# A change to a kernel

A Trainium2 kernel in Tile for eight cores. Each change is traced through the code before it is run; then its result is given, and at the end why.

## The inputs

From the reference program:

~~~python
D_MODEL = 1024
BATCH = 1
SEQ = 1024
DEPTH = 1
CHUNK = 64
Q_BLOCK = 128
EPS = 1e-6
DIFF_HEADS = 8
DIFF_DH = 64
DIFF_W = DIFF_HEADS * 2 * DIFF_DH
CH_HEADS = 8
CH_DH = 64
CH_W = CH_HEADS * CH_DH
CH_LEFT = 8
REL_CLIP = 128
PEER_HEADS = 8
PEER_NKEYS = 128
PEER_NEXP = PEER_NKEYS * PEER_NKEYS
PEER_DKEY = 128
PEER_TOPK = 16
PEER_BLOCK = 128
IN_SIZES = (DIFF_W, DIFF_W, DIFF_W, CH_W, CH_W, CH_W, D_MODEL, D_MODEL)
IN_COLS = sum(IN_SIZES)
IN_SPLITS = tuple(int(s) for s in np.cumsum(IN_SIZES)[:-1])
kernel_name = "hybrid_diffattn_chunkattn_peer"
_drawn_inputs = setup_float32
def setup_float32(seed: int = 0) -> dict:
    key = jax.random.key(0)
    ks = jax.random.split(key, 20)
    n = jax.random.normal
    f32 = jnp.float32
    L, D = DEPTH, D_MODEL
    return {
        "x": n(ks[0], (BATCH, SEQ, D), f32),
        "norm1_w": 1.0 + 0.02 * n(ks[1], (L, D), f32),
        "w_in": n(ks[2], (L, D, IN_COLS), f32) * D ** -0.5,
        "b_gate": 0.01 * n(ks[3], (L, 2 * D), f32),
        "diff_lq1": 0.1 * n(ks[4], (L, DIFF_DH), f32),
        "diff_lk1": 0.1 * n(ks[5], (L, DIFF_DH), f32),
        "diff_lq2": 0.1 * n(ks[6], (L, DIFF_DH), f32),
        "diff_lk2": 0.1 * n(ks[7], (L, DIFF_DH), f32),
        "diff_subln_w": 1.0 + 0.02 * n(ks[8], (L, 2 * DIFF_DH), f32),
        "chunk_rel_bias": 0.1 * n(ks[9], (L, CH_HEADS, 2 * REL_CLIP + 1), f32),
        "w_branch_diff": n(ks[10], (L, DIFF_W, D), f32) * DIFF_W ** -0.5,
        "w_branch_chunk": n(ks[11], (L, CH_W, D), f32) * CH_W ** -0.5,
        "w_out": n(ks[12], (L, D, D), f32) * D ** -0.5,
        "norm2_w": 1.0 + 0.02 * n(ks[13], (L, D), f32),
        "peer_wq": n(ks[14], (L, D, PEER_HEADS * PEER_DKEY), f32) * D ** -0.5,
        "peer_keys": n(ks[15], (L, PEER_HEADS, 2, PEER_NKEYS, PEER_DKEY // 2), f32) * (PEER_DKEY // 2) ** -0.5,
        "peer_u": n(ks[16], (L, PEER_NEXP, D), f32) * D ** -0.5,
        "peer_v": n(ks[17], (L, PEER_NEXP, D), f32) * D ** -0.5,
        "final_norm_w": 1.0 + 0.02 * n(ks[18], (D,), f32),
    }
def setup_float32(seed=0):
    import zlib
    import numpy as np
    out = dict(_drawn_inputs(seed))
    spreads = {}
    factors = {'norm1_w': 3.607,
     'b_gate': 8.0,
     'diff_lk1': 4.352,
     'diff_lq2': 4.58,
     'diff_subln_w': 6.741,
     'chunk_rel_bias': 8.0,
     'norm2_w': 8.0,
     'peer_wq': 4.093,
     'peer_keys': 4.087,
     'peer_u': 4.519,
     'peer_v': 4.069,
     'final_norm_w': 2.907}
    for name, (base, spread) in spreads.items():
        noise = np.random.default_rng([zlib.crc32(name.encode()), seed]).standard_normal(out[name].shape)
        drawn = base * np.exp(spread * noise) if base else spread * noise
        out[name] = __import__('jax').numpy.asarray(drawn.astype(out[name].dtype))
    for name, factor in factors.items():
        out[name] = (out[name] * factor).astype(out[name].dtype)
    return out
def setup_inputs():
    return {k: jnp.asarray(v).astype(jnp.bfloat16) for k, v in setup_float32(0).items()}
~~~

## The kernel

This version passes the check below. Parts that the changes do not touch are left out, as marked.

~~~python
import numpy as np
import ml_dtypes
import concourse.bass as bass
from concourse import mybir
DT = mybir.dt
BF, F16, F32, I32 = DT.bfloat16, DT.float16, DT.float32, DT.int32
ALU = mybir.AluOpType
AF = mybir.ActivationFunctionType
AX = mybir.AxisListType
GROUPS = [list(range(8))]
NEG = -1e30
EPS = 1e-6
LAM_INIT = 0.2
def input_shard_spec():
    return {}
def _tables():
    k = np.arange(1024)
    pos = np.zeros((8, 2, 1024), np.float32)
    cor = np.zeros((8, 128, 128), np.float32)
    q = np.arange(128)[:, None]
    kk = np.arange(128)[None, :]
    for h in range(8):
        sl = 2.0 ** -(h + 1)
        pos[h, 0] = sl * (k // 32 * 32)
        pos[h, 1] = sl * (k % 32)
        cor[h] = np.where(kk // 64 > q // 64, NEG, np.where(kk > q, -2.0 * sl * (kk - q), 0.0))
    m4 = np.where((q >= 64) & (kk < 64), NEG, 0.0)
    m0 = np.where((q < 64) & (kk >= 64), NEG, 0.0)
    msk = np.stack([m4, m0], 1)
    b = lambda a: np.ascontiguousarray(a.astype(ml_dtypes.bfloat16))
    return b(pos), b(cor), b(msk)
BIG = [
    ('uT', 32, (0, 5)),
    ('wbd', 16, (0.6, 2)),
    ('x2A0', 8, (1.6, 5)),
    ('Gr3', 8, (4, 6)),
    ('Gr2', 8, (4, 6)),
    ('Wg', 32, (0, 2)),
    ('Gr0', 8, (4, 6)),
    ('hg0', 4, (3, 6)),
    ('Gs1', 8, (4, 5)),
    ('hg1', 4, (3, 6)),
    ('x2A1', 8, (1.6, 5)),
    ('wbc', 8, (0.6, 2)),
    ('ioX', 4, (3, 4.9)),
    ('V2', 8, (4, 6)),
    ('Gs0', 8, (4, 5)),
    ('wot', 16, (0.6, 2)),
    ('sk', 8, (3, 3.9)),
    ('xT', 16, (0, 0.5)),
    ('hR', 4, (1.6, 3.9)),
    ('X', 16, (0, 0)),
    ('hg3', 4, (3, 6)),
    ('hg7', 4, (3, 6)),
    ('Bt_0', 4, (4, 4.9)),
    ('V3', 8, (4, 6)),
    ('wq', 16, (0.6, 3)),
    ('V0', 8, (4, 6)),
    ('Gr1', 8, (4, 6)),
    ('ofd', 4, (0.4, 1)),
    ('Whi', 6, (0, 0.5)),
    ('V1', 8, (4, 6)),
    ('xw', 4, (0.6, 1.5)),
    ('KBD', 4, (0.6, 3)),
    ('eq0', 4, (3, 3.9)),
    ('hg2', 4, (3, 6)),
    ('h1T', 4, (2, 3)),
    ('osd', 2, (0.4, 2)),
    ('eq1', 4, (3, 3.9)),
    ('Wraw', 6, (0, 0)),
    ('qc1', 2, (0, 1)),
    ('At_1', 4, (4, 4.9)),
    ('rsb', 4, (0, 0.5)),
    ('hg6', 4, (3, 6)),
    ('k1_1', 2, (0, 1)),
    ('ya1', 2.03125, (5.5, 6)),
    ('hg5', 4, (3, 6)),
    ('Vt', 3, (0, 1)),
    ('q2_0', 2, (0, 1)),
    ('k2_1', 2, (0, 1)),
    ('hRt', 4, (3, 6)),
    ('h1w', 4, (2, 2)),
    ('q2_1', 2, (0, 1)),
    ('p_0', 2, (0.4, 1)),
    ('q1_1', 2, (0, 1)),
    ('Or6', 2, (5.5, 6)),
    ('Wvr', 3, (0, 0)),
    ('ya5', 2.03125, (5.5, 6)),
    ('junk', 2, (0, 6)),
    ('Wlo', 6, (0, 0.5)),
    ('At_0', 4, (4, 4.9)),
    ('xoT', 2, (0, 2)),
    ('qcl', 2, (0, 1)),
    ('yo_2', 2, (6, 6)),
    ('Ob_1', 2, (6, 6)),
    ('Ob_2', 2, (6, 6)),
    ('pT_0', 2, (0.4, 1)),
    ('Wv', 3, (0, 0.5)),
    ('Or7', 2, (5.5, 6)),
    ('ya2', 2.03125, (5.5, 6)),
    ('Bt_1', 4, (4, 4.9)),
    ('x2T', 2, (2, 3)),
    ('pT_1', 2, (0.4, 1)),
    ('k1_0', 2, (0, 1)),
    ('qT', 2, (3, 3)),
    ('tf_0', 2, (0, 0.5)),
    ('keyr', 2, (0, 2)),
    ('h1h', 2, (2, 3)),
    ('ioA', 4, (3, 3.9)),
    ('Or2', 2, (5.5, 6)),
    ('k2_0', 2, (0, 1)),
    ('gt', 4, (0.6, 2)),
    ('m1_0', 2, (2, 2)),
    ('ya6', 2.03125, (5.5, 6)),
    ('hg4', 4, (3, 6)),
    ('Or0', 2, (5.5, 6)),
    ('q1_0', 2, (0, 1)),
    ('xgT', 2, (0.6, 2)),
    ('yo_1', 2, (6, 6)),
    ('m2_0', 2, (2, 2)),
    ('ya0', 2.03125, (5.5, 6)),
    ('ya4', 2.03125, (5.5, 6)),
    ('p_1', 2, (0.4, 1)),
    ('odT', 2, (2, 2)),
    ('tf_1', 2, (0, 0.5)),
    ('mgT', 2, (2, 2)),
    ('wfb', 2, (4, 6)),
    ('kc1', 2, (0, 1)),
    ('yo_0', 2, (6, 6)),
    ('m1_1', 2, (2, 2)),
    ('sq', 2, (2, 2)),
    ('m2_1', 2, (2, 2)),
    ('Or4', 2, (5.5, 6)),
    ('ya7', 2.03125, (5.5, 6)),
    ('ya3', 2.03125, (5.5, 6)),
    ('Or3', 2, (5.5, 6)),
    ('Or1', 2, (5.5, 6)),
    ('Or5', 2, (5.5, 6)),
    ('ord', 2, (0.6, 2)),
    ('Ob_0', 2, (6, 6)),
    ('xo', 2, (0, 0)),
]
PAIRS = [(a, b) for a in range(16) for b in range(16 // (a + 1))]
def kernel(tc, ins, outs):
    nc = tc.nc
    pid = nc.partition_id()
    x, w_in = ins["x"][0], ins["w_in"][0]
    out = outs[0][0]
    pos_np, cor_np, msk_np = _tables()
# ... lines 150 to 152 left out
    tab = np.array([(a << 4) | b for a, b in PAIRS], np.int32)
    tab_d = nc.inline_tensor(np.ascontiguousarray(np.broadcast_to(tab, (128, 50))), name="c_tab")
    tn_d = nc.dram_tensor("toep", [128, 768], BF)
    LIMIT = 207 * 1024
    with tc.sbuf_pool(name="mem", bufs=1) as mem, tc.psum_pool(name="ps", bufs=1) as pp:
        placed = []
        reserved = {}
        def find(size, ph):
            off = 0
            for lo, hi, p in sorted(placed):
                if p[0] <= ph[1] and ph[0] <= p[1] and lo < off + size and off < hi:
                    off = hi
            assert off + size <= LIMIT, (off, size, ph)
            placed.append((off, off + size, ph))
            return off
        for nm, kb, ph in BIG:
            reserved[nm] = find(int(kb * 1024), ph)
        def T(shape, dtype, name, ph):
            size = int(np.prod(shape[1:])) * (2 if dtype in (BF, F16) else 4)
            size = (size + 31) // 32 * 32
            off = reserved[name] if name in reserved else find(size, ph)
            return mem.tile(list(shape), dtype, name=name, offset=off)
        rots = {}
        def R(shape, dtype, name, bufs, ph):
            if name not in rots:
                rots[name] = [0, [T(shape, dtype, f"{name}_{i}", ph) for i in range(bufs)]]
            rots[name][0] += 1
            return rots[name][1][rots[name][0] % bufs]
        def ps2(name="s2"):
            return pp.tile([128, 1024], F32, name=name, tag="s2", bufs=2)
        def ps1(shape=(128, 512), dtype=F32, name="t1"):
            return pp.tile(list(shape), dtype, name=name, tag="t1", bufs=3)
        def psf(shape=(128, 512), dtype=F32, name="f"):
            return pp.tile(list(shape), dtype, name=name, tag="f", bufs=1)
        uT = T([128, 8, 2048], BF, "uT", (0, 5))
        Wg = T([128, 8, 2048], BF, "Wg", (0, 2))
        X = T([128, 8, 1024], BF, "X", (0, 0))
        xT = T([128, 8, 1024], BF, "xT", (0, 0.5))
        Wraw = T([128, 8, 384], BF, "Wraw", (0, 0))
        Whi = T([128, 8, 384], BF, "Whi", (0, 0.5))
        Wlo = T([128, 8, 384], BF, "Wlo", (0, 0.5))
        QK = {}
        for nm in (["q1_0", "q2_0", "k1_0", "k2_0", "q1_1", "q2_1", "k1_1", "k2_1", "qc1", "qcl", "kc1"]):
            QK[nm] = T([128, 1024], BF, nm, (0, 1))
        Wvr = T([128, 8, 192], BF, "Wvr", (0, 0))
        Wv = T([128, 8, 192], F16, "Wv", (0, 0.5))
        Vt = T([128, 8, 192], F16, "Vt", (0, 1))
        junk = T([128, 1024], BF, "junk", (0, 6))
# ... lines 201 to 207 left out
        nc.vector.tensor_scalar(out=idb[:], in0=iof[:], scalar1=iop[:], scalar2=None, op0=ALU.is_equal)
        idh = T([128, 128], F16, "idh", (0, 6))
        nc.vector.tensor_copy(out=idh[:], in_=idb[:])
        idf = T([128, 128], F32, "idf", (0, 6))
        nc.vector.tensor_copy(out=idf[:], in_=idb[:])
        onef = T([128, 128], F32, "onef", (0, 1.5))
        nc.gpsimd.memset(onef[:], 1.0)
        oneb = T([128, 128], BF, "oneb", (0, 2))
        nc.gpsimd.memset(oneb[:], 1.0)
        qs2 = T([128, 1], F32, "qs2", (0, 1))
        nc.gpsimd.memset(qs2[0:64, :], 0.125)
        nc.gpsimd.memset(qs2[64:128, :], 1.0)
        mhalf = T([128, 16], F32, "mhalf", (0, 6))
        nc.gpsimd.memset(mhalf[:], -0.5)
        wv3 = w_in.rearrange("(a p) c -> p a c", p=128)
        n1r = T([8, 128], BF, "n1r", (0, 0))
        nc.sync.dma_start(out=n1r[:], in_=ins["norm1_w"][0].rearrange("(a p) -> a p", p=128))
        def load_w(j):
            c0, wd = [(0, 128), (1024, 128), (3072, 64), (3584, 64)][j]
            d0 = [0, 128, 256, 320][j]
            nc.sync.dma_start(out=Wraw[:, :, d0:d0 + wd], in_=wv3[:, :, bass.ds(pid * wd + c0, wd)])
        def load_x(i):
            nc.sync.dma_start(out=X[:, i, :], in_=x[i * 128:(i + 1) * 128, :])
        def load_xT(t0, t1):
            nc.sync.dma_start_transpose(out=xT[:, :, t0:t1], in_=x[t0:t1, :])
        load_w(0)
        load_xT(0, 256)
        load_xT(256, 512)
        load_w(1)
        load_w(2)
        load_w(3)
        for i in range(4):
            load_x(i)
        load_xT(512, 1024)
        nc.sync.dma_start(out=Wvr[:, :, 0:128], in_=wv3[:, :, bass.ds(pid * 128 + 2048, 128)])
        nc.sync.dma_start(out=Wvr[:, :, 128:192], in_=wv3[:, :, bass.ds(pid * 64 + 4096, 64)])
        for i in range(4, 8):
            load_x(i)
        relr = T([128, 257], BF, "relr", (0, 1))
        nc.sync.dma_start(out=relr[:], in_=ins["chunk_rel_bias"][0][bass.ds(pid, 1), :].broadcast_to([128, 257]))
        posf = pos_d[:].rearrange("h r k -> (h r) k")
        for nm, p0 in (("k2_0", 64), ("k2_1", 0)):
            nc.gpsimd.memset(QK[nm][p0:p0 + 64, :], 0.0)
        for nm, p0 in (("q2_0", 64), ("q2_1", 0)):
            nc.gpsimd.memset(QK[nm][p0:p0 + 64, :], 1.0)
        for nm, p0 in (("k2_0", 64), ("k2_1", 0)):
            nc.sync.dma_start(out=QK[nm][p0:p0 + 2, :], in_=posf[bass.ds(pid * 2, 2), :])
# ... lines 255 to 268 left out
        xo = T([128, 1024], BF, "xo", (0, 0))
        nc.sync.dma_start(out=xo[:], in_=x[bass.ds(pid * 128, 128), :])
        xoT = T([128, 8, 128], BF, "xoT", (0, 2))
        nc.sync.dma_start_transpose(out=xoT[:], in_=x[bass.ds(pid * 128, 128), :])
        BT = T([128, 5, 128], BF, "BT", (0, 1))
# ... lines 274 to 287 left out
        keyr = T([128, 8, 2, 64], BF, "keyr", (0, 2))
        nc.sync.dma_start(out=keyr[:], in_=ins["peer_keys"][0].rearrange("h f n d -> n h f d"))
        def rsqrt_mean(dst, ss, n, tmp):
            nc.vector.tensor_scalar(out=tmp, in0=ss, scalar1=1.0 / n, scalar2=EPS, op0=ALU.mult, op1=ALU.add)
            nc.gpsimd.tensor_tensor(out=dst, in0=tmp, in1=mhalf[:, 0:dst.shape[1]], op=ALU.pow)
# ... lines 293 to 296 left out
        ss = T([128, 9], F32, "ss", (0, 2))
        rs = T([128, 9], F32, "rs", (0, 2))
        rt = T([128, 9], F32, "rt", (0, 0))
        rsb = T([128, 1024], F32, "rsb", (0, 0.5))
        def split_w(col):
            cs = slice(col * 128, (col + 1) * 128)
            for d in range(8):
                nc.scalar.activation(out=Whi[:, d, cs], in_=Wraw[:, d, cs], func=AF.Copy, scale=w1c[:, d:d + 1])
                nc.vector.scalar_tensor_tensor(out=Wlo[:, d, cs], in0=Wraw[:, d, cs], scalar=w1c[:, d:d + 1], in1=Whi[:, d, cs],
                                               op0=ALU.mult, op1=ALU.subtract)
        def square_x(i):
            nc.scalar.activation(out=junk[:], in_=X[:, i, :], func=AF.Square, accum_out=ss[:, i:i + 1])
        def spread_rs(hf):
            sl = slice(hf * 4, hf * 4 + 4)
            rsqrt_mean(rs[:, sl], ss[:, sl], 1024.0, rt[:, sl])
            rp = ps2("rp")[:, 0:512]
            for i in range(4):
                dg = R([128, 128], F32, "dg", 2, (0, 0))
                nc.vector.tensor_scalar(out=dg[:], in0=idf[:], scalar1=rs[:, hf * 4 + i:hf * 4 + i + 1], scalar2=None, op0=ALU.mult)
                nc.tensor.matmul(rp[:, i * 128:(i + 1) * 128], lhsT=onef[:], rhs=dg[:], start=True, stop=True)
            nc.scalar.copy(out=rsb[:, hf * 512:(hf + 1) * 512], in_=rp)
        L, H = slice(0, 64), slice(64, 128)
        def project(col, hf, ps):
            store_qk(col, hf, project_mm(col, hf, ps))
        def project_mm(col, hf, ps):
            sl = slice(hf * 512, (hf + 1) * 512)
            pq = ps(name="pq")
            step = 256 if col == 0 and hf == 0 else 512
            for t0 in range(0, 512, step):
                for d in range(8):
                    for k, W in enumerate((Whi, Wlo)):
                        nc.tensor.matmul(pq[:, t0:t0 + step], lhsT=W[:, d, col * 128:(col + 1) * 128], rhs=xT[:, d, hf * 512 + t0:hf * 512 + t0 + step],
                                         start=(d == 0 and k == 0), stop=(d == 7 and k == 1))
            return pq
        def store_qk(col, hf, pq):
            sl = slice(hf * 512, (hf + 1) * 512)
            tf = R([128, 512], F32, "tf", 2, (0, 0.5))
            sc = (0.125, None, qs2[:, 0:1])[col]
            if sc is None:
                nc.vector.tensor_tensor(out=tf[:], in0=pq[:], in1=rsb[:, sl], op=ALU.mult)
            else:
                nc.vector.scalar_tensor_tensor(out=tf[:], in0=pq[:], scalar=sc, in1=rsb[:, sl], op0=ALU.mult, op1=ALU.mult)
            if col == 0:
                for j, (nat, oth) in enumerate(((L, H), (H, L))):
                    a, b = QK[f"q1_{j}"], QK[f"q2_{j}"]
                    nc.scalar.copy(out=a[nat, sl], in_=tf[nat, :])
                    (nc.gpsimd if hf else nc.vector).tensor_tensor(out=b[nat, sl], in0=tf[nat, :], in1=a[nat, sl], op=ALU.subtract)
                    nc.vector.tensor_copy(out=a[oth, sl], in_=a[nat, sl])
            elif col == 1:
                for j, (nat, oth) in enumerate(((L, H), (H, L))):
                    a, b = QK[f"k1_{j}"], QK[f"k2_{j}"]
                    nc.scalar.copy(out=a[nat, sl], in_=tf[nat, :])
                    nc.vector.tensor_copy(out=b[nat, sl], in_=a[nat, sl])
                    nc.vector.tensor_tensor(out=a[oth, sl], in0=tf[nat, :], in1=a[nat, sl], op=ALU.subtract)
            else:
                qc1, qcl, kc1 = QK["qc1"], QK["qcl"], QK["kc1"]
                nc.scalar.copy(out=qc1[L, sl], in_=tf[L, :])
                (nc.gpsimd if hf else nc.vector).tensor_tensor(out=qcl[L, sl], in0=tf[L, :], in1=qc1[L, sl], op=ALU.subtract)
                nc.vector.tensor_copy(out=qc1[H, sl], in_=qc1[L, sl])
                kh = R([128, 512], BF, "kh", 2, (0, 0.5))
                nc.scalar.copy(out=kh[H, :], in_=tf[H, :])
                nc.vector.tensor_copy(out=kc1[L, sl], in_=kh[H, :])
                (nc.gpsimd if hf else nc.vector).tensor_tensor(out=kc1[H, sl], in0=tf[H, :], in1=kh[H, :], op=ALU.subtract)
        def values(i, ps):
            pv = ps([128, 192], F32, "pv")
            for d in range(8):
                nc.tensor.matmul(pv[:], lhsT=xT[:, d, i * 128:(i + 1) * 128], rhs=Wv[:, d, :], start=d == 0, stop=d == 7)
            nc.vector.tensor_scalar(out=Vt[:, i, :], in0=pv[:], scalar1=rs[:, i:i + 1], scalar2=None, op0=ALU.mult)
        with tc.manual_schedule(engines={mybir.EngineType.PE, mybir.EngineType.Activation, mybir.EngineType.DVE, mybir.EngineType.Pool}):
            split_w(0)
            split_w(1)
            split_w(2)
            for i in range(4):
                square_x(i)
            pqs = [project_mm(col, 0, ps1) for col in range(3)]
            spread_rs(0)
            for col in range(3):
                store_qk(col, 0, pqs[col])
            for d in range(8):
                nc.gpsimd.tensor_scalar(out=Wv[:, d, :], in0=Wvr[:, d, :], scalar1=w1c[:, d:d + 1], scalar2=None, op0=ALU.mult)
            for i in range(4):
                values(i, ps1)
        for i in range(4, 8):
            square_x(i)
        nc.scalar.activation(out=junk[:], in_=xo[:], func=AF.Square, accum_out=ss[:, 8:9])
        spread_rs(1)
        rsqrt_mean(rs[:, 8:9], ss[:, 8:9], 1024.0, rt[:, 8:9])
        lp = T([128, 2, 64], F32, "lp", (0, 1))
        ld = T([128, 2], F32, "ld", (0, 1))
        lam = T([128, 1], F32, "lam", (0, 1))
        for i in range(2):
            nc.vector.tensor_tensor(out=lp[:, i, :], in0=lamv[:, 2 * i, :], in1=lamv[:, 2 * i + 1, :], op=ALU.mult)
        nc.vector.reduce_sum(out=ld[:], in_=lp[:], axis=AX.X)
        le = T([128, 2], F32, "le", (0, 1))
        nc.scalar.activation(out=le[:], in_=ld[:], func=AF.Exp)
        nc.vector.tensor_tensor(out=lam[:], in0=le[:, 1:2], in1=le[:, 0:1], op=ALU.subtract)
        nc.vector.tensor_scalar(out=lam[:], in0=lam[:], scalar1=-LAM_INIT, scalar2=None, op0=ALU.add)
        cc = relr[:, 256:257]
        nc.vector.tensor_tensor(out=BT[:, 4, :], in0=T0[:], in1=msk[:, 1, :], op=ALU.add)
        nc.vector.tensor_tensor(out=BT[:, 0, :], in0=msk[:, 0, :], in1=cc.broadcast_to([128, 128]), op=ALU.add)
        nc.vector.tensor_copy(out=BT[:, 1:3, :], in_=cc.unsqueeze(2).broadcast_to([128, 2, 128]))
        cp = ps1([128, 24], BF, "cp")
        nc.tensor.transpose(cp[:], colr[0:24, :], idb[0:24, 0:24])
        colc = T([128, 24], F32, "colc", (0, 2))
# ... lines 401 to 404 left out
        ofd = T([128, 8, 128], F32, "ofd", (0.4, 1))
# ... lines 406 to 410 left out
        ors = T([128, 8], F32, "ors", (0.4, 1))
        def softmax_T(s, n, qb, j):
            nb = n // 128
            nc.vector.reduce_max(out=mx[:, qb, j:j + 1], in_=s[:, 0:n], axis=AX.X, negate=True)
            p = R([128, 1024], F16, "p", 2, (0.4, 1))
            nc.scalar.activation(out=p[:, 0:n], in_=s[:, 0:n], func=AF.Exp, bias=mx[:, qb, j:j + 1], accum_out=zz[:, qb, j:j + 1])
            nc.vector.reciprocal(out=zr[:, qb, j:j + 1], in_=zz[:, qb, j:j + 1])
            pt = ps1([128, 8, 128], F16, "pt")
            for b in range(nb):
                nc.tensor.transpose(pt[:, b, :], p[:, b * 128:(b + 1) * 128], idh[:])
            pT = R([128, 8, 128], F16, "pT", 2, (0.4, 1))
            if (qb + j) % 2 == 0:
                nc.scalar.copy(out=pT[:, 0:nb, :], in_=pt[:, 0:nb, :])
            else:
                nc.vector.tensor_copy(out=pT[:, 0:nb, :], in_=pt[:, 0:nb, :])
            return pT
        def attend(qb):
            qs = slice(qb * 128, (qb + 1) * 128)
            n = (qb + 1) * 128
            po = ps1([128, 320], F32, "po")
            for j in range(2):
                s = ps2()
                for c0 in range(0, n, 512):
                    c1 = min(c0 + 512, n)
                    last = c1 == n
                    nc.tensor.matmul(s[:, c0:c1], lhsT=QK[f"q1_{j}"][:, qs], rhs=QK[f"k1_{j}"][:, c0:c1], start=True, stop=False)
                    nc.tensor.matmul(s[:, c0:c1], lhsT=QK[f"q2_{j}"][:, qs], rhs=QK[f"k2_{j}"][:, c0:c1], start=False, stop=not last)
                    if last:
                        nc.tensor.matmul(s[:, n - 128:n], lhsT=idb[:], rhs=cor[:], start=False, stop=True)
                pT = softmax_T(s, n, qb, j)
                for b in range(qb + 1):
                    nc.tensor.matmul(po[:, j * 128:(j + 1) * 128], lhsT=pT[:, b, :], rhs=Vt[:, b, 0:128], start=b == 0, stop=b == qb)
            b0 = max(0, qb - 4)
            nb = qb + 1 - b0
            n = nb * 128
            s = ps2()
            for c0 in range(0, n, 512):
                c1 = min(c0 + 512, n)
                nc.tensor.matmul(s[:, c0:c1], lhsT=QK["qc1"][:, qs], rhs=QK["kc1"][:, b0 * 128 + c0:b0 * 128 + c1], start=True, stop=False)
                nc.tensor.matmul(s[:, c0:c1], lhsT=QK["qcl"][0:64, qs], rhs=QK["kc1"][0:64, b0 * 128 + c0:b0 * 128 + c1], start=False, stop=False)
                bt = BT[:].rearrange("p a b -> p (a b)")[:, 640 - n + c0:640 - n + c1]
                nc.tensor.matmul(s[:, c0:c1], lhsT=idb[:], rhs=bt, start=False, stop=True)
            pT = softmax_T(s, n, qb, 2)
            for b in range(nb):
                nc.tensor.matmul(po[:, 256:320], lhsT=pT[:, b, :], rhs=Vt[:, b0 + b, 128:192], start=b == 0, stop=b == nb - 1)
            t1 = R([128, 128], F32, "t1", 2, (0.4, 1))
            nc.vector.tensor_scalar(out=t1[:], in0=po[:, 0:128], scalar1=zr[:, qb, 0:1], scalar2=None, op0=ALU.mult)
            t2 = R([128, 128], F32, "t2", 2, (0.4, 1))
            nc.vector.tensor_scalar(out=t2[:], in0=po[:, 128:256], scalar1=zr[:, qb, 1:2], scalar2=lam[:], op0=ALU.mult, op1=ALU.mult)
            nc.vector.tensor_tensor(out=ofd[:, qb, :], in0=t1[:], in1=t2[:], op=ALU.add)
            nc.scalar.activation(out=junk[:, 0:128], in_=ofd[:, qb, :], func=AF.Square, accum_out=oss[:, qb:qb + 1])
            rsqrt_mean(ors[:, qb:qb + 1], oss[:, qb:qb + 1], 128.0, ort[:, qb:qb + 1])
            nc.vector.tensor_scalar(out=osc[:, qb, :], in0=po[:, 256:320], scalar1=zr[:, qb, 2:3], scalar2=None, op0=ALU.mult)
            nc.vector.scalar_tensor_tensor(out=osd[:, qb, :], in0=ofd[:, qb, :], scalar=ors[:, qb:qb + 1], in1=subw8[:],
                                           op0=ALU.mult, op1=ALU.mult)
        subw8 = T([128, 128], F32, "subw8", (0, 1))
        nc.gpsimd.tensor_scalar(out=subw8[:], in0=subw[:], scalar1=1.0 - LAM_INIT, scalar2=None, op0=ALU.mult)
        for qb in range(4):
            attend(qb)
        for col in range(3):
            project(col, 1, psf)
        for i in range(4, 8):
            values(i, psf)
        for qb in range(4, 8):
            attend(qb)
        with tc.manual_schedule(engines={mybir.EngineType.PE}):
            ord_ = T([128, 8, 128], F16, "ord", (0.6, 2))
            orc = T([128, 8, 64], F16, "orc", (0.6, 2))
            def exchange(dst, src, **kw):
                with tc.collective(replica_groups=GROUPS, shared_outs=[dst], sems=1) as c:
                    inc = c.remote_dma_broadcast_einops(dst, src, remote_sem=c.sems[0], **kw)
                    c.wait_inc(c.sems[0], inc, acquire=[dst])
            with tc.collective(replica_groups=GROUPS, shared_outs=[ord_[:], orc[:]], sems=2) as cl:
# ... lines 484 to 486 left out
                cl.wait_inc(cl.sems[1], i1, acquire=[ord_[:]])
            wbd = T([128, 8, 1024], BF, "wbd", (0.6, 2))
            wbc = T([128, 4, 1024], BF, "wbc", (0.6, 2))
            wot = T([128, 8, 1024], BF, "wot", (0.6, 2))
            wq = T([128, 8, 1024], BF, "wq", (0.6, 3))
            nc.sync.dma_start(out=wbd[:], in_=ins["w_branch_diff"][0].rearrange("(a p) c -> p a c", p=128))
# ... lines 493 to 504 left out
            gt = T([128, 16, 128], F16, "gt", (0.6, 2))
            def gate(c4):
                pg = (psf if c4 < 2 else ps1)([128, 4, 128], F32, "pg")
                for i in range(4):
                    c = c4 * 4 + i
                    for d in range(8):
                        nc.tensor.matmul(pg[:, i, :], lhsT=Wg[:, d, c * 128:(c + 1) * 128], rhs=xgT[:, d, :], start=d == 0, stop=d == 7)
                for i in range(4):
                    c = c4 * 4 + i
                    nc.scalar.activation(out=gt[:, c, :], in_=pg[:, i, :], func=AF.Tanh, scale=0.5, bias=colc[:, c:c + 1])
            KBD = T([128, 8, 256], BF, "KBD", (0.6, 3))
# ... lines 516 to 596 left out
            phs = {}
            def hidden(lo, hi):
                for u in range(lo, hi):
                    e, hf = u // 2, u % 2
                    if hf == 0:
                        phs[e] = ps2("ph")
                    for d in range(8):
                        nc.tensor.matmul(phs[e][:, hf * 512:(hf + 1) * 512], lhsT=uT[:, d, e * 128:(e + 1) * 128], rhs=x2A[hf][:, :, d, :], start=d == 0, stop=d == 7)
                    if hf == 1:
                        nc.scalar.activation(out=hg[e // 2][:, e % 2, :, :].rearrange("p r (a t) -> p a r t", a=2),
                                             in_=phs[e][:].rearrange("p (a r t) -> p a r t", a=2, r=8), func=AF.Gelu)
# ... lines 608 to 667 left out
        with tc.manual_schedule(engines={mybir.EngineType.PE, mybir.EngineType.Activation, mybir.EngineType.DVE}):
# ... lines 669 to 700 left out
            gb = T([128, 128], BF, "gb", (3, 3.9))
            nc.vector.tensor_tensor(out=kh_(gb), in0=ge[:], in1=gs[:].unsqueeze(2).broadcast_to([128, 8, 16]), op=ALU.mult)
            hidden(10, 12)
            tp = ps1([128, 3, 128], BF, "tpi")
            nc.tensor.transpose(tp[:, 0, :], idxT[0][:, 0, :], idb[:])
            nc.tensor.transpose(tp[:, 1, :], idxT[1][:, 0, :], idb[:])
# ... lines 707 to 709 left out
            hidden(12, 13)
            Vs = []
            for i in range(4):
                V = T([128, 4, 1024], BF, f"V{i}", (4, 6))
                nc.sync.dma_start(out=V[:], in_=v3[:, bass.ds(pid * 16 + 4 * i, 4), :])
                Vs.append(V)
            wfb = T([128, 1024], BF, "wfb", (4, 6))
            nc.sync.dma_start(out=wfb[:], in_=ins["final_norm_w"][:].unsqueeze(0).broadcast_to([128, 1024]))
        with tc.manual_schedule(engines={mybir.EngineType.PE, mybir.EngineType.Activation, mybir.EngineType.DVE}):
            Gs = [T([128, 128, 32], BF, f"Gs{i}", (4, 5)) for i in range(2)] * 2
            Gr = [T([128, 8, 16, 32], BF, f"Gr{i}", (4, 6)) for i in range(4)]
            def gate_matrix(c):
                ts_ = slice(c * 16, (c + 1) * 16)
                At = R([128, 128, 16], BF, "At", 2, (4, 4.9))
                Bt = R([128, 128, 16], BF, "Bt", 2, (4, 4.9))
                bc = lambda i: ig[:, i, ts_].unsqueeze(1).broadcast_to([128, 128, 16])
                nc.vector.tensor_tensor(out=Bt[:], in0=ioX[:], in1=bc(0), op=ALU.is_equal)
                nc.vector.tensor_tensor(out=At[:], in0=ioX[:], in1=bc(1), op=ALU.is_equal)
                nc.vector.tensor_tensor(out=Bt[:], in0=Bt[:], in1=bc(2), op=ALU.mult)
                for q in range(4):
                    if q % 2 == 0:
                        hidden(13 + 2 * c + q // 2, 14 + 2 * c + q // 2)
                    pg = (psf if q == 3 else ps1)([128, 4, 128], F32, "pgG")
                    for i in range(4):
                        t = q * 4 + i
# ... lines 735 to 743 left out
            hidden(29, 32)
            def weigh(ep, hh):
                hv = hg[ep][:, :, :, hh * 32:(hh + 1) * 32]
                nc.vector.tensor_tensor(out=hv, in0=hv, in1=Gr[hh][:, :, 2 * ep:2 * ep + 2, :].rearrange("p r i t -> p i r t"), op=ALU.mult)
            for hh in range(3):
                for ep in range(6):
# ... lines 750 to 754 left out
            for hh in range(4):
                weigh(7, hh)
            Ors = [T([128, 8, 128], BF, f"Or{r}", (5.5, 6)) for r in range(8)]
            yas = [T([128, 8, 65], F32, f"ya{r}", (5.5, 6)) for r in range(8)]
            def columns(r, acc, dh):
                cs = slice(dh * 512, (dh + 1) * 512)
                for e in range(16):
                    nc.tensor.matmul(acc[:, cs], lhsT=hg[e // 2][:, e % 2, r, :], rhs=Vs[e // 4][:, e % 4, cs], start=e == 0, stop=e == 15)
            def send_block(r, acc):
                Ob = R([128, 8, 128], BF, "Ob", 3, (6, 6))
                Of = Ob[:].rearrange("p a b -> p (a b)")
                nc.scalar.copy(out=Of[:, 0:512], in_=acc[:, 0:512])
                nc.vector.tensor_copy(out=Of[:, 512:1024], in_=acc[:, 512:1024])
                exchange(Ors[r][:], Ob[:], rearrange="R p S f -> S p R f")
            def finish_block(r):
                h2 = R([128, 128], F32, "h2", 2, (6, 6))
                if r < 7:
                    sm = R([128, 128], F32, "sm", 2, (6, 6))
                    nc.vector.reduce_sum(out=sm[:], in_=Ors[r][:].rearrange("p k c -> p c k"), axis=AX.X)
                else:
                    sm = ps1([128, 128], F32, "pf")
                    for k in range(8):
                        nc.tensor.matmul(sm[:], lhsT=idb[:], rhs=Ors[r][:, k, :], start=k == 0, stop=k == 7)
                nc.vector.tensor_tensor(out=h2[:], in0=sm[:], in1=hRt[:, r, :], op=ALU.add)
                ys = R([128, 65], F32, "ys", 3, (6, 6))
                nc.scalar.activation(out=junk[:, 0:128], in_=h2[:], func=AF.Square, accum_out=ys[:, 64:65])
                nc.vector.tensor_copy(out=ys[:, 0:64].bitcast(F16), in_=h2[:])
                ya = yas[r]
                exchange(ya[:], ys[:], repeat="R p f -> S p R f")
                s3 = R([128, 2], F32, "s3", 2, (6, 6))
                nc.vector.reduce_sum(out=s3[:, 0:1], in_=ya[:, :, 64], axis=AX.X)
                rsqrt_mean(s3[:, 1:2], s3[:, 0:1], 1024.0, s3[:, 0:1])
                yo = R([128, 8, 128], BF, "yo", 3, (6, 6))
                nc.vector.scalar_tensor_tensor(out=yo[:], in0=ya[:].bitcast(F16)[:, :, 0:128], scalar=s3[:, 1:2], in1=wfb[:].rearrange("p (r c) -> p r c", r=8),
                                               op0=ALU.mult, op1=ALU.mult)
                nc.sync.dma_start(out=out[r * 128:(r + 1) * 128, :], in_=yo[:].rearrange("p r c -> p (r c)"))
            for r in range(8):
                acc = ps2("acc")
                columns(r, acc, 0)
                if r:
                    finish_block(r - 1)
                columns(r, acc, 1)
                send_block(r, acc)
            finish_block(7)
~~~

## The check

Each version is built for the chip and then run in the instruction-level simulator with its race detector on. The run must end, and the outputs must be finite and agree with the reference within bounds. A version can fail by a data race, a semaphore race, a deadlock, NaN or inf, wrong values, a read of memory that it has not written, or a refusal by the build. The simulator fills memory that was never written with NaN and refuses most reads of bytes that still belong to an earlier tile. Tile gives a tile its slot at its first write; tiles of one tag take their slots in the order in which the code first writes them, while other ready work may be reordered; a deadlock over slots is found when the kernel is built.

## Change 1, to the kernel above

~~~diff
--- before.py
+++ after.py
@@ -31,114 +31,110 @@
     return b(pos), b(cor), b(msk)
 BIG = [
     ('uT', 32, (0, 5)),
-    ('wbd', 16, (0.6, 2)),
+    ('wq', 16, (0.6, 3)),
     ('x2A0', 8, (1.6, 5)),
     ('Gr3', 8, (4, 6)),
-    ('Gr2', 8, (4, 6)),
+    ('x2A1', 8, (1.6, 5)),
+    ('xT', 16, (0, 0.5)),
+    ('hg0', 4, (3, 6)),
+    ('hRt', 4, (3, 6)),
+    ('Gs1', 8, (4, 5)),
+    ('X', 16, (0, 0)),
     ('Wg', 32, (0, 2)),
+    ('hg2', 4, (3, 6)),
+    ('wot', 16, (0.6, 2)),
+    ('wbd', 16, (0.6, 2)),
+    ('ioA', 4, (3, 3.9)),
+    ('wbc', 8, (0.6, 2)),
+    ('eq0', 4, (3, 3.9)),
+    ('KBD', 4, (0.6, 3)),
+    ('Whi', 6, (0, 0.5)),
+    ('Bt_0', 4, (4, 4.9)),
+    ('hg6', 4, (3, 6)),
+    ('hR', 4, (1.6, 3.9)),
+    ('V0', 8, (4, 6)),
+    ('hg1', 4, (3, 6)),
+    ('V3', 8, (4, 6)),
+    ('hg7', 4, (3, 6)),
+    ('Gr1', 8, (4, 6)),
+    ('junk', 2, (0, 6)),
     ('Gr0', 8, (4, 6)),
-    ('hg0', 4, (3, 6)),
-    ('Gs1', 8, (4, 5)),
-    ('hg1', 4, (3, 6)),
-    ('x2A1', 8, (1.6, 5)),
-    ('wbc', 8, (0.6, 2)),
-    ('ioX', 4, (3, 4.9)),
     ('V2', 8, (4, 6)),
     ('Gs0', 8, (4, 5)),
-    ('wot', 16, (0.6, 2)),
+    ('Gr2', 8, (4, 6)),
+    ('V1', 8, (4, 6)),
+    ('eq1', 4, (3, 3.9)),
+    ('Vt', 3, (0, 1)),
     ('sk', 8, (3, 3.9)),
-    ('xT', 16, (0, 0.5)),
-    ('hR', 4, (1.6, 3.9)),
-    ('X', 16, (0, 0)),
+    ('gt', 4, (0.6, 2)),
+    ('Wraw', 6, (0, 0)),
+    ('ioX', 4, (3, 4.9)),
+    ('h1T', 4, (2, 3)),
+    ('Wlo', 6, (0, 0.5)),
+    ('hg5', 4, (3, 6)),
+    ('kc1', 2, (0, 1)),
+    ('q2_0', 2, (0, 1)),
+    ('pT_0', 2, (0.4, 1)),
+    ('xoT', 2, (0, 2)),
+    ('hg4', 4, (3, 6)),
+    ('Wv', 3, (0, 0.5)),
+    ('At_1', 4, (4, 4.9)),
+    ('At_0', 4, (4, 4.9)),
+    ('Or2', 2, (5.5, 6)),
+    ('p_1', 2, (0.4, 1)),
+    ('q2_1', 2, (0, 1)),
+    ('k2_1', 2, (0, 1)),
+    ('qcl', 2, (0, 1)),
+    ('q1_1', 2, (0, 1)),
+    ('xgT', 2, (0.6, 2)),
+    ('ya7', 2.03125, (5.5, 6)),
+    ('keyr', 2, (0, 2)),
+    ('xw', 4, (0.6, 1.5)),
+    ('k1_1', 2, (0, 1)),
+    ('ofd', 4, (0.4, 1)),
+    ('ya3', 2.03125, (5.5, 6)),
+    ('k1_0', 2, (0, 1)),
+    ('ya1', 2.03125, (5.5, 6)),
+    ('Bt_1', 4, (4, 4.9)),
+    ('Ob_2', 2, (6, 6)),
+    ('x2T', 2, (2, 3)),
     ('hg3', 4, (3, 6)),
-    ('hg7', 4, (3, 6)),
-    ('Bt_0', 4, (4, 4.9)),
-    ('V3', 8, (4, 6)),
-    ('wq', 16, (0.6, 3)),
-    ('V0', 8, (4, 6)),
-    ('Gr1', 8, (4, 6)),
-    ('ofd', 4, (0.4, 1)),
-    ('Whi', 6, (0, 0.5)),
-    ('V1', 8, (4, 6)),
-    ('xw', 4, (0.6, 1.5)),
-    ('KBD', 4, (0.6, 3)),
-    ('eq0', 4, (3, 3.9)),
-    ('hg2', 4, (3, 6)),
-    ('h1T', 4, (2, 3)),
     ('osd', 2, (0.4, 2)),
-    ('eq1', 4, (3, 3.9)),
-    ('Wraw', 6, (0, 0)),
+    ('Wvr', 3, (0, 0)),
+    ('h1w', 4, (2, 2)),
+    ('p_0', 2, (0.4, 1)),
+    ('tf_1', 2, (0, 0.5)),
+    ('Ob_1', 2, (6, 6)),
+    ('rsb', 4, (0, 0.5)),
+    ('m1_1', 2, (2, 2)),
+    ('Or0', 2, (5.5, 6)),
+    ('Ob_0', 2, (6, 6)),
+    ('Or5', 2, (5.5, 6)),
+    ('ya4', 2.03125, (5.5, 6)),
+    ('m2_0', 2, (2, 2)),
+    ('pT_1', 2, (0.4, 1)),
+    ('tf_0', 2, (0, 0.5)),
+    ('xo', 2, (0, 0)),
+    ('odT', 2, (2, 2)),
+    ('ya0', 2.03125, (5.5, 6)),
+    ('ya2', 2.03125, (5.5, 6)),
+    ('mgT', 2, (2, 2)),
+    ('h1h', 2, (2, 3)),
+    ('sq', 2, (2, 2)),
+    ('qT', 2, (3, 3)),
+    ('Or3', 2, (5.5, 6)),
+    ('k2_0', 2, (0, 1)),
+    ('q1_0', 2, (0, 1)),
+    ('ord', 2, (0.6, 2)),
+    ('ya6', 2.03125, (5.5, 6)),
+    ('Or4', 2, (5.5, 6)),
+    ('Or7', 2, (5.5, 6)),
+    ('Or1', 2, (5.5, 6)),
     ('qc1', 2, (0, 1)),
-    ('At_1', 4, (4, 4.9)),
-    ('rsb', 4, (0, 0.5)),
-    ('hg6', 4, (3, 6)),
-    ('k1_1', 2, (0, 1)),
-    ('ya1', 2.03125, (5.5, 6)),
-    ('hg5', 4, (3, 6)),
-    ('Vt', 3, (0, 1)),
-    ('q2_0', 2, (0, 1)),
-    ('k2_1', 2, (0, 1)),
-    ('hRt', 4, (3, 6)),
-    ('h1w', 4, (2, 2)),
-    ('q2_1', 2, (0, 1)),
-    ('p_0', 2, (0.4, 1)),
-    ('q1_1', 2, (0, 1)),
+    ('ya5', 2.03125, (5.5, 6)),
+    ('m1_0', 2, (2, 2)),
     ('Or6', 2, (5.5, 6)),
-    ('Wvr', 3, (0, 0)),
-    ('ya5', 2.03125, (5.5, 6)),
-    ('junk', 2, (0, 6)),
-    ('Wlo', 6, (0, 0.5)),
-    ('At_0', 4, (4, 4.9)),
-    ('xoT', 2, (0, 2)),
-    ('qcl', 2, (0, 1)),
-    ('yo_2', 2, (6, 6)),
-    ('Ob_1', 2, (6, 6)),
-    ('Ob_2', 2, (6, 6)),
-    ('pT_0', 2, (0.4, 1)),
-    ('Wv', 3, (0, 0.5)),
-    ('Or7', 2, (5.5, 6)),
-    ('ya2', 2.03125, (5.5, 6)),
-    ('Bt_1', 4, (4, 4.9)),
-    ('x2T', 2, (2, 3)),
-    ('pT_1', 2, (0.4, 1)),
-    ('k1_0', 2, (0, 1)),
-    ('qT', 2, (3, 3)),
-    ('tf_0', 2, (0, 0.5)),
-    ('keyr', 2, (0, 2)),
-    ('h1h', 2, (2, 3)),
-    ('ioA', 4, (3, 3.9)),
-    ('Or2', 2, (5.5, 6)),
-    ('k2_0', 2, (0, 1)),
-    ('gt', 4, (0.6, 2)),
-    ('m1_0', 2, (2, 2)),
-    ('ya6', 2.03125, (5.5, 6)),
-    ('hg4', 4, (3, 6)),
-    ('Or0', 2, (5.5, 6)),
-    ('q1_0', 2, (0, 1)),
-    ('xgT', 2, (0.6, 2)),
-    ('yo_1', 2, (6, 6)),
-    ('m2_0', 2, (2, 2)),
-    ('ya0', 2.03125, (5.5, 6)),
-    ('ya4', 2.03125, (5.5, 6)),
-    ('p_1', 2, (0.4, 1)),
-    ('odT', 2, (2, 2)),
-    ('tf_1', 2, (0, 0.5)),
-    ('mgT', 2, (2, 2)),
-    ('wfb', 2, (4, 6)),
-    ('kc1', 2, (0, 1)),
-    ('yo_0', 2, (6, 6)),
-    ('m1_1', 2, (2, 2)),
-    ('sq', 2, (2, 2)),
     ('m2_1', 2, (2, 2)),
-    ('Or4', 2, (5.5, 6)),
-    ('ya7', 2.03125, (5.5, 6)),
-    ('ya3', 2.03125, (5.5, 6)),
-    ('Or3', 2, (5.5, 6)),
-    ('Or1', 2, (5.5, 6)),
-    ('Or5', 2, (5.5, 6)),
-    ('ord', 2, (0.6, 2)),
-    ('Ob_0', 2, (6, 6)),
-    ('xo', 2, (0, 0)),
 ]
 PAIRS = [(a, b) for a in range(16) for b in range(16 // (a + 1))]
 def kernel(tc, ins, outs):
@@ -223,15 +219,16 @@
         n1r = T([8, 128], BF, "n1r", (0, 0))
         nc.sync.dma_start(out=n1r[:], in_=ins["norm1_w"][0].rearrange("(a p) -> a p", p=128))
         def load_w(j):
-            c0, wd = [(0, 128), (1024, 128), (3072, 64), (3584, 64)][j]
+            c0, wd = [None, (1024, 128), (3072, 64), (3584, 64)][j]
             d0 = [0, 128, 256, 320][j]
             nc.sync.dma_start(out=Wraw[:, :, d0:d0 + wd], in_=wv3[:, :, bass.ds(pid * wd + c0, wd)])
         def load_x(i):
             nc.sync.dma_start(out=X[:, i, :], in_=x[i * 128:(i + 1) * 128, :])
         def load_xT(t0, t1):
             nc.sync.dma_start_transpose(out=xT[:, :, t0:t1], in_=x[t0:t1, :])
-        load_w(0)
         load_xT(0, 256)
+        for i in range(2):
+            nc.sync.dma_start(out=Wraw[:, 4 * i:4 * i + 4, 0:128], in_=wv3[:, 4 * i:4 * i + 4, bass.ds(pid * 128, 128)])
         load_xT(256, 512)
         load_w(1)
         load_w(2)
@@ -320,7 +317,7 @@
             store_qk(col, hf, project_mm(col, hf, ps))
         def project_mm(col, hf, ps):
             sl = slice(hf * 512, (hf + 1) * 512)
-            pq = ps(name="pq")
+            pq = ps(name="pq")[:, 0:512]
             step = 256 if col == 0 and hf == 0 else 512
             for t0 in range(0, 512, step):
                 for d in range(8):
@@ -333,9 +330,9 @@
             tf = R([128, 512], F32, "tf", 2, (0, 0.5))
             sc = (0.125, None, qs2[:, 0:1])[col]
             if sc is None:
-                nc.vector.tensor_tensor(out=tf[:], in0=pq[:], in1=rsb[:, sl], op=ALU.mult)
+                nc.vector.tensor_tensor(out=tf[:], in0=pq, in1=rsb[:, sl], op=ALU.mult)
             else:
-                nc.vector.scalar_tensor_tensor(out=tf[:], in0=pq[:], scalar=sc, in1=rsb[:, sl], op0=ALU.mult, op1=ALU.mult)
+                nc.vector.scalar_tensor_tensor(out=tf[:], in0=pq, scalar=sc, in1=rsb[:, sl], op0=ALU.mult, op1=ALU.mult)
             if col == 0:
                 for j, (nat, oth) in enumerate(((L, H), (H, L))):
                     a, b = QK[f"q1_{j}"], QK[f"q2_{j}"]
@@ -370,17 +367,28 @@
                 square_x(i)
             pqs = [project_mm(col, 0, ps1) for col in range(3)]
             spread_rs(0)
-            for col in range(3):
-                store_qk(col, 0, pqs[col])
+            store_qk(0, 0, pqs[0])
+            square_x(4)
+            square_x(5)
+            store_qk(1, 0, pqs[1])
+            square_x(6)
+            square_x(7)
+            store_qk(2, 0, pqs[2])
+            nc.scalar.activation(out=junk[:], in_=xo[:], func=AF.Square, accum_out=ss[:, 8:9])
             for d in range(8):
                 nc.gpsimd.tensor_scalar(out=Wv[:, d, :], in0=Wvr[:, d, :], scalar1=w1c[:, d:d + 1], scalar2=None, op0=ALU.mult)
+            pqs = [project_mm(0, 1, psf)]
             for i in range(4):
                 values(i, ps1)
-        for i in range(4, 8):
-            square_x(i)
-        nc.scalar.activation(out=junk[:], in_=xo[:], func=AF.Square, accum_out=ss[:, 8:9])
-        spread_rs(1)
-        rsqrt_mean(rs[:, 8:9], ss[:, 8:9], 1024.0, rt[:, 8:9])
+            pq2 = ps2("pq2")
+            for col in (1, 2):
+                pqs.append(project_mm(col, 1, lambda name: pq2[:, (col - 1) * 512:col * 512]))
+            spread_rs(1)
+            for col in range(3):
+                store_qk(col, 1, pqs[col])
+            rsqrt_mean(rs[:, 8:9], ss[:, 8:9], 1024.0, rt[:, 8:9])
+            for i in range(4, 8):
+                values(i, ps1)
         lp = T([128, 2, 64], F32, "lp", (0, 1))
         ld = T([128, 2], F32, "ld", (0, 1))
         lam = T([128, 1], F32, "lam", (0, 1))
@@ -429,7 +437,7 @@
             n = (qb + 1) * 128
             po = ps1([128, 320], F32, "po")
             for j in range(2):
-                s = ps2()
+                s = ps2() if n > 512 else psf(name="s1")
                 for c0 in range(0, n, 512):
                     c1 = min(c0 + 512, n)
                     last = c1 == n
@@ -443,7 +451,7 @@
             b0 = max(0, qb - 4)
             nb = qb + 1 - b0
             n = nb * 128
-            s = ps2()
+            s = ps2() if n > 512 else psf(name="s1")
             for c0 in range(0, n, 512):
                 c1 = min(c0 + 512, n)
                 nc.tensor.matmul(s[:, c0:c1], lhsT=QK["qc1"][:, qs], rhs=QK["kc1"][:, b0 * 128 + c0:b0 * 128 + c1], start=True, stop=False)
@@ -465,13 +473,7 @@
                                            op0=ALU.mult, op1=ALU.mult)
         subw8 = T([128, 128], F32, "subw8", (0, 1))
         nc.gpsimd.tensor_scalar(out=subw8[:], in0=subw[:], scalar1=1.0 - LAM_INIT, scalar2=None, op0=ALU.mult)
-        for qb in range(4):
-            attend(qb)
-        for col in range(3):
-            project(col, 1, psf)
-        for i in range(4, 8):
-            values(i, psf)
-        for qb in range(4, 8):
+        for qb in (7, 0, 6, 1, 5, 2, 4, 3):
             attend(qb)
         with tc.manual_schedule(engines={mybir.EngineType.PE}):
             ord_ = T([128, 8, 128], F16, "ord", (0.6, 2))
@@ -713,8 +715,8 @@
                 V = T([128, 4, 1024], BF, f"V{i}", (4, 6))
                 nc.sync.dma_start(out=V[:], in_=v3[:, bass.ds(pid * 16 + 4 * i, 4), :])
                 Vs.append(V)
-            wfb = T([128, 1024], BF, "wfb", (4, 6))
-            nc.sync.dma_start(out=wfb[:], in_=ins["final_norm_w"][:].unsqueeze(0).broadcast_to([128, 1024]))
+            wfr = T([128, 128], BF, "wfr", (4, 6))
+            nc.sync.dma_start(out=wfr[:], in_=ins["final_norm_w"][bass.ds(pid * 128, 128)].unsqueeze(0).broadcast_to([128, 128]))
         with tc.manual_schedule(engines={mybir.EngineType.PE, mybir.EngineType.Activation, mybir.EngineType.DVE}):
             Gs = [T([128, 128, 32], BF, f"Gs{i}", (4, 5)) for i in range(2)] * 2
             Gr = [T([128, 8, 16, 32], BF, f"Gr{i}", (4, 6)) for i in range(4)]
@@ -760,12 +762,8 @@
                 cs = slice(dh * 512, (dh + 1) * 512)
                 for e in range(16):
                     nc.tensor.matmul(acc[:, cs], lhsT=hg[e // 2][:, e % 2, r, :], rhs=Vs[e // 4][:, e % 4, cs], start=e == 0, stop=e == 15)
-            def send_block(r, acc):
-                Ob = R([128, 8, 128], BF, "Ob", 3, (6, 6))
-                Of = Ob[:].rearrange("p a b -> p (a b)")
-                nc.scalar.copy(out=Of[:, 0:512], in_=acc[:, 0:512])
-                nc.vector.tensor_copy(out=Of[:, 512:1024], in_=acc[:, 512:1024])
-                exchange(Ors[r][:], Ob[:], rearrange="R p S f -> S p R f")
+            wfo = T([128, 128], F32, "wfo", (5, 6))
+            nc.gpsimd.tensor_scalar(out=wfo[:], in0=wfr[:], scalar1=32.0, scalar2=None, op0=ALU.mult)
             def finish_block(r):
                 h2 = R([128, 128], F32, "h2", 2, (6, 6))
                 if r < 7:
@@ -778,21 +776,28 @@
                 nc.vector.tensor_tensor(out=h2[:], in0=sm[:], in1=hRt[:, r, :], op=ALU.add)
                 ys = R([128, 65], F32, "ys", 3, (6, 6))
                 nc.scalar.activation(out=junk[:, 0:128], in_=h2[:], func=AF.Square, accum_out=ys[:, 64:65])
-                nc.vector.tensor_copy(out=ys[:, 0:64].bitcast(F16), in_=h2[:])
-                ya = yas[r]
-                exchange(ya[:], ys[:], repeat="R p f -> S p R f")
+                nc.vector.tensor_tensor(out=ys[:, 0:64].bitcast(F16), in0=h2[:], in1=wfo[:], op=ALU.mult)
+                exchange(yas[r][:], ys[:], repeat="R p f -> S p R f")
+            def store_block(r):
                 s3 = R([128, 2], F32, "s3", 2, (6, 6))
-                nc.vector.reduce_sum(out=s3[:, 0:1], in_=ya[:, :, 64], axis=AX.X)
-                rsqrt_mean(s3[:, 1:2], s3[:, 0:1], 1024.0, s3[:, 0:1])
+                nc.vector.reduce_sum(out=s3[:, 0:1], in_=yas[r][:, :, 64], axis=AX.X)
+                nc.gpsimd.tensor_scalar(out=s3[:, 1:2], in0=s3[:, 0:1], scalar1=1024.0 * EPS, scalar2=-0.5, op0=ALU.add, op1=ALU.pow)
                 yo = R([128, 8, 128], BF, "yo", 3, (6, 6))
-                nc.vector.scalar_tensor_tensor(out=yo[:], in0=ya[:].bitcast(F16)[:, :, 0:128], scalar=s3[:, 1:2], in1=wfb[:].rearrange("p (r c) -> p r c", r=8),
-                                               op0=ALU.mult, op1=ALU.mult)
+                nc.vector.tensor_scalar(out=yo[:], in0=yas[r][:].bitcast(F16)[:, :, 0:128], scalar1=s3[:, 1:2], scalar2=None, op0=ALU.mult)
                 nc.sync.dma_start(out=out[r * 128:(r + 1) * 128, :], in_=yo[:].rearrange("p r c -> p (r c)"))
             for r in range(8):
                 acc = ps2("acc")
+                Ob = R([128, 8, 128], BF, "Ob", 3, (6, 6))
+                Of = Ob[:].rearrange("p a b -> p (a b)")
                 columns(r, acc, 0)
+                nc.scalar.copy(out=Of[:, 0:512], in_=acc[:, 0:512])
                 if r:
                     finish_block(r - 1)
                 columns(r, acc, 1)
-                send_block(r, acc)
+                nc.scalar.copy(out=Of[:, 512:768], in_=acc[:, 512:768])
+                nc.vector.tensor_copy(out=Of[:, 768:1024], in_=acc[:, 768:1024])
+                exchange(Ors[r][:], Ob[:], rearrange="R p S f -> S p R f")
+                if r:
+                    store_block(r - 1)
             finish_block(7)
+            store_block(7)
~~~

### Trace

1. The diff in order.
 - `BIG` is reordered; the entries `wfb`, `yo_0`, `yo_1`, `yo_2` are gone.
 - Column 0 of `Wraw` is loaded by two DMAs of four d rows each, after `load_xT(0, 256)`.
 - `project_mm` returns `[:, 0:512]`; `store_qk` takes `pq` without `[:]`.
 - The half-1 projections, `spread_rs(1)` and `values(4..7)` move into the first manual block; tags `f`, `s2`, `t1`.
 - `attend` scores with n <= 512 use `psf`, and qb order becomes 7,0,6,1,5,2,4,3.
 - `wfb` [128,1024] becomes `wfr` [128,128], with `wfo` = 32 * `wfr` on gpsimd.
 - The tail: `Ob` copies are split, the final weight is applied before the exchange, and `store_block` is split off and delayed.

2. Does the new `BIG` order fit 207 KiB? `find` is first fit, so the large entries can be placed by hand, in KiB. `uT` 0-32, `wq` 32-48, `x2A0` 48-56, `Gr3` 32-40, `x2A1` 56-64, `xT` 32-48, `hg0` 64-68, `hRt` 68-72, `Gs1` 40-48, `X` 48-64, `Wg` 64-96, `hg2` 72-76, `wot` 96-112, `wbd` 112-128, `wbc` 128-136, `KBD` 136-140, `hR` 140-144, `junk` 144-146, `Gr2` 146-154, `V1` 154-162, `ioX` 162-166, `hg5` 166-170, `hg4` 170-174. The range 48-64 is idle from phase 0.4 to 1.5, so `pT_0`, `p_1`, `xw`, `ofd`, `p_0`, `pT_1` land there. The remaining (0,1) tiles, two KiB each, stack above 150 and end near 186. More than 15 KiB remains for small tiles.

3. Where do the dropped names go? `T` uses `reserved[name] if name in reserved else find(size, ph)`, so each `yo_i` takes 2 KiB at phase (6,6). By then `uT`, `x2A*` and `Gs*` (64 KiB) have expired, against about 32.25 KiB of `Or*`/`ya*` and 6 of `Ob`. `wfr` takes 256 bytes, less than `wfb` did. Space closes.

4. Does the new address map expose a phase label that is untrue? The labels touched here become easier to meet: `X`, `xo` and `rt` (0,0), `xT`, `tf`, `rsb`, `Wlo` (0,0.5) now have their last reads before any `attend`, hence before the first write of a (0.4,1) tile. The phase-3 users are partly left out; their labels are unchanged.

5. `load_w` has `None` at j=0, and the remaining calls are `load_w(1)`, `load_w(2)`, `load_w(3)`. The loop covers d 0-3 and 4-7, columns `pid * 128`, the old `pid * wd + 0`. All of `Wraw[:, :, 0:128]` is written before `split_w(0)`.

6. First manual block: can engine order and PSUM slots cross? Tag `t1`: three `pq` tiles, then `pv0..3`. DVE order is dg(0), store 0, 1, 2, then the `pv` evacuations. PE `values(0)` waits for store 0 on DVE; `values(3)` waits for the `pv0` evacuation, already ahead on DVE. Tag `f`: `project_mm(0, 1, psf)` takes the one slot and `store_qk(0, 1)` frees it; no other `f` write occurs until `attend`. Tag `s2`: `rp` slot one, `pq2` slot two, the second `rp` reuses the first after `nc.scalar.copy(out=rsb...)`, which is earlier on ACT. No wait points backwards.

7. `dg` has two buffers and four writes per `spread_rs`. In the second call DVE's third `dg` waits for PE's first `rp` matmul, behind `project_mm(1,1)` and `(2,1)`. Those need only `Whi`, `Wlo`, `xT` and `pq2`, none pending on DVE after that point. It closes.

8. ACT now has `square_x(4..7)` and the `xo` square between stores. They read `X` and `xo`, filled by DMAs that do not wait on those ACT operations in the printed lines. `ss[:, 4:8]` is complete before `spread_rs(1)`, and `ss[:, 8:9]` before the last `rsqrt_mean`. Pool runs the `Wv` scaling before the half-1 subtractions; `values(0)` only needs the former.

9. The lambda gives `pq2[:, (col - 1) * 512:col * 512]`, called at once, so `col` is 1 then 2: columns 0-511 and 512-1023, one bank each. The second `[:, 0:512]` is the whole view. Each group's `start` therefore clears only its own bank; the Trainium skill's PSUM page says a first matmul clears the bits of the bank containing its output.

10. `attend`. For qb=7, n=1024 and the window n=640: both use `ps2`. For qb=0, n=128 uses `psf`, one chunk, `last` true. For qb=3, n=512 fits exactly; the window is also 512. For qb=4, n=640 uses `ps2` in chunks 512 and 128. `p`, `pt`, `pT` are read only to n or nb. The statistics are indexed by `qb`, so order does not matter. Every QK and `Vt` block is already stored. With one `f` slot, j=1 scores wait for j=0's max and exp, which depend on no later `f` tile.

11. Is the final norm the same value? The old scale is (S/1024 + EPS)^-0.5 = 32 * (S + 1024*EPS)^-0.5. The new code uses `scalar1=1024.0 * EPS, scalar2=-0.5` and puts 32 in `wfo`. `accum_out` is still taken from unweighted `h2`. `wfr` reads `final_norm_w` at `pid * 128`; the old view gave source r the columns r*128 to r*128+127, the same block.

12. Can fp16 overflow after the factor 32*w? w is about 2.9, at most near 3.2, so the factor is about 100 and `h2` would have to exceed about 650. With `norm2_w` 8 and `peer_u` 4.5 the hidden pre-activation has spread near 36; `peer_v` elements are near 0.13. Taking the gates as normalised per head (those lines are left out), outputs are tens at most, so products stay under about 10^4. Relative precision of fp16 is unchanged.

13. Two engines now read one `acc` bank: ACT 512:768 and DVE 768:1024. The Trainium skill's PSUM page says reads by both engines of one bank and quadrant collide. Both accesses are to one tile, and the scheduler's bank-level tracking serializes a same-bank pair of two engines within a tensor. The first ACT copy reads the other bank while `columns(r, acc, 1)` runs. It closes without a collision.

14. Tail order across cores. At r=0 `Or0` is sent; at r=1 `ya0`, then `Or1`, then `store_block(0)`; at r=7 `ya6`, `Or7`, `store_block(6)`, then `finish_block(7)` and `store_block(7)`. The exchange order is Or0, ya0, Or1, ya1, as before. DVE's reduce of `Ors[r-1]` waits only for blocks every core sent one trip earlier; `store_block(r-1)` waits for `ya[r-1]`, sent before `Or[r]`. No cycle. `s3` column 0 is written by the reduce before gpsimd reads it.

15. Operand legality: gpsimd reads only SBUF in `wfo` and `s3`. A gpsimd `tensor_scalar` with `ALU.pow` is a new form; the old code used `tensor_tensor` pow with `mhalf`. The Trainium skill does not say whether it is refused, so a small risk stays. `yo` reads `[:, :, 0:128]` of the fp16 view, all received bytes.

16. No fault follows from the printed lines. The riskiest new access is the shared-bank read of `acc` by ACT and DVE, closed by the same-tile bank serialization in step 13; the pow form comes next. The forecast is a pass.

Verdict before the run: it passes the check (chance of passing: 82 in 100).

### Result

The version was refused by the build.

~~~text
AssertionError: tensor_scalar on nc.gpsimd: op0=add and op1=pow must each be one of bypass, add, subtract, mult, max, min, is_equal, is_gt, is_ge, is_le, is_lt, the Pool engine's TENSOR_SCALAR op set (neuron-cc: NCC_IXCG966 "Instruction engine check failed (Pool)"; a bit-vector op pair is a Vector-engine-only form there, NCC_IBIR766). not_equal and the bit-vector ops run on nc.vector.tensor_scalar; divide, pow, mod and abs_max on neither engine's tensor_scalar
~~~

## Trying a fix

The message refuses a `tensor_scalar` on `nc.gpsimd` with `op0=add` and `op1=pow`. That is the line of `store_block` that computes `s3[:, 1:2]`, first built at r = 1 by `store_block(0)`; `pow` is not in the listed Pool op set. The change set it off by fusing the add and the power, where the old `rsqrt_mean` used two instructions. Step 15 named the form but left it undecided. A repair that leaves `wfo` as it is has to keep (S + 1024*EPS)^-0.5, because `wfo` already holds the factor 32. Neither engine's `tensor_scalar` takes `pow`, so moving the line to `nc.vector` would not help. The add goes to `nc.vector.tensor_scalar`, the power to `nc.gpsimd.tensor_tensor` with `mhalf`, the form that `rsqrt_mean` already uses. The other printed `nc.gpsimd.tensor_scalar` calls use only `mult`.

~~~diff
--- before.py
+++ after.py
@@ -782,5 +782,6 @@
                 s3 = R([128, 2], F32, "s3", 2, (6, 6))
                 nc.vector.reduce_sum(out=s3[:, 0:1], in_=yas[r][:, :, 64], axis=AX.X)
-                nc.gpsimd.tensor_scalar(out=s3[:, 1:2], in0=s3[:, 0:1], scalar1=1024.0 * EPS, scalar2=-0.5, op0=ALU.add, op1=ALU.pow)
+                nc.vector.tensor_scalar(out=s3[:, 0:1], in0=s3[:, 0:1], scalar1=1024.0 * EPS, scalar2=None, op0=ALU.add)
+                nc.gpsimd.tensor_tensor(out=s3[:, 1:2], in0=s3[:, 0:1], in1=mhalf[:, 0:1], op=ALU.pow)
                 yo = R([128, 8, 128], BF, "yo", 3, (6, 6))
                 nc.vector.tensor_scalar(out=yo[:], in0=yas[r][:].bitcast(F16)[:, :, 0:128], scalar1=s3[:, 1:2], scalar2=None, op0=ALU.mult)
~~~

Both new instructions have forms that the passing kernel already builds, and `mhalf` is labelled (0, 6), so it is still live. The in-place add follows the reduce on DVE, and the power waits for it; no tile is added. The refusal stopped the build before the first `yo` was placed, so space for three 2 KiB `yo` buffers, slot scheduling, races and fp16 range remain untested. The trace found all of these closed, which makes a pass likely. Chance of passing: 82 in 100.

The patched version passed the check.

The run confirms that the split form builds and that the version agrees with the reference; the patched version was not run on a chip. The patch cures the fault for the check and keeps `wfo`, giving up only the fused add and power, at one more DVE instruction. The forecast says the trace found fp16 range "closed", yet step 12 rested that on "Taking the gates as normalised per head (those lines are left out)".

## Why change 1 failed

The deciding rule is in the message: both ops of a Pool `tensor_scalar` must come from its list, and the power is not on it. It is applied as the instruction is built, so no data value or schedule matters. Before the change `rsqrt_mean` protected these lines: it gave `nc.vector.tensor_scalar` only mult and add, and left the power to a gpsimd `tensor_tensor`.

On a chip. The build refuses this version, so no program exists and nothing reaches a chip.

The trace in hindsight. Step 15 met the deciding line, noted that "A gpsimd `tensor_scalar` with `ALU.pow` is a new form", and then left it as "a small risk". Step 16 ranked it second and forecast a pass. Legality was assumed although nothing had closed the question. The printed code held the warning: `rsqrt_mean` spends a separate gpsimd `tensor_tensor` and a whole constant tile `mhalf`, memset to -0.5, just to apply the power. That detour has little point if a scalar -0.5 could be given to `tensor_scalar`. The printed lines do not state the op list, so they make the refusal likely, not certain.

Step 11's algebra is right, and the patched version, which keeps it, passed; but the step tested the value and not the instruction that computes it. Step 2 says the (0,1) tiles are "two KiB each", and "stack above 150", although `Vt` is a (0,1) tile of three KiB that first fit puts at 140-143, in bytes that `hR` takes only from phase 1.6, and it gives "end near 186" without the addition; the pass shows that the space suffices, not that figure.

To carry over. When a change folds a two-instruction computation into one `tensor_scalar`, check each of `op0` and `op1` against the set that engine accepts: `pow` is refused in `tensor_scalar` on both gpsimd and vector, while `rsqrt_mean`'s gpsimd `tensor_tensor` with `pow` builds.
